# A change to a kernel

A Trainium2 kernel in Tile. Each change is traced through the code before it is run; then its result is given, and at the end why.

## The inputs

From the reference program:

~~~python
D_MODEL = 1024
BATCH = 1
SEQ = 512
DEPTH = 2
GRID_W = 64
CTX_LEN = 256
N_MIXERS = 4
HEAD_DIM = 64
GQA_HEADS = 16
GQA_KV_HEADS = 4
CONV_WIDTH = 31
DIFF_HEADS = 8
DIFF_V_DIM = 2 * HEAD_DIM
SWA_HEADS = 16
SWA_KV_HEADS = 4
WINDOW = 128
Q_BLOCK = 128
D_FF = 4 * D_MODEL
ROPE_THETA = 10000.0
EPS = 1e-6
NEG_INF = -1e30
kernel_name = 'hybrid_interleaved_dit_prefix_trunk'
_drawn_inputs = setup_inputs
def setup_inputs(seed: int = 0) -> dict:
    key = jax.random.key(seed)
    ks = iter(jax.random.split(key, 48))
    D = D_MODEL
    def nrm(shape, scale):
        return jax.random.normal(next(ks), shape, jnp.float32) * scale
    def gain(shape):
        return 1.0 + nrm(shape, 0.02)
    nA, nB, nC, nD = (_n_layers_of(m) for m in range(N_MIXERS))
    gqa_w = (GQA_HEADS + 2 * GQA_KV_HEADS) * HEAD_DIM
    swa_w = (SWA_HEADS + 2 * SWA_KV_HEADS) * HEAD_DIM
    return {
        'x': nrm((BATCH, SEQ, D), 1.0),
        'c': nrm((BATCH, D), 1.0),
        'ctx': nrm((BATCH, CTX_LEN, D), 1.0),
        'c_ctx': nrm((D,), 1.0),
        'norm1_g': gain((DEPTH, D)),
        'norm2_g': gain((DEPTH, D)),
        'mod_w': nrm((DEPTH, D, 6 * D), 0.5 * D ** -0.5),
        'mod_b': nrm((DEPTH, 6 * D), 0.02),
        'mlp_up': nrm((DEPTH, D, D_FF), D ** -0.5),
        'mlp_down': nrm((DEPTH, D_FF, D), D_FF ** -0.5),
        'gqa_w_qkv': nrm((nA, D, gqa_w), D ** -0.5),
        'gqa_q_g': gain((nA, HEAD_DIM)),
        'gqa_k_g': gain((nA, HEAD_DIM)),
        'gqa_w_o': nrm((nA, GQA_HEADS * HEAD_DIM, D), (GQA_HEADS * HEAD_DIM) ** -0.5),
        'conv_w_pw1': nrm((nB, D, 2 * D), D ** -0.5),
        'conv_b_pw1': nrm((nB, 2 * D), 0.02),
        'conv_w_dw': nrm((nB, CONV_WIDTH, D), CONV_WIDTH ** -0.5),
        'conv_b_dw': nrm((nB, D), 0.02),
        'conv_ln_g': gain((nB, D)),
        'conv_ln_b': nrm((nB, D), 0.02),
        'conv_w_pw2': nrm((nB, D, D), D ** -0.5),
        'conv_b_pw2': nrm((nB, D), 0.02),
        'diff_w_qkv': nrm((nC, D, 3 * DIFF_HEADS * DIFF_V_DIM), D ** -0.5),
        'diff_q_g': gain((nC, HEAD_DIM)),
        'diff_k_g': gain((nC, HEAD_DIM)),
        'diff_lam_q1': nrm((nC, HEAD_DIM), 0.1),
        'diff_lam_k1': nrm((nC, HEAD_DIM), 0.1),
        'diff_lam_q2': nrm((nC, HEAD_DIM), 0.1),
        'diff_lam_k2': nrm((nC, HEAD_DIM), 0.1),
        'diff_subln_g': gain((nC, DIFF_V_DIM)),
        'diff_w_o': nrm((nC, DIFF_HEADS * DIFF_V_DIM, D), (DIFF_HEADS * DIFF_V_DIM) ** -0.5),
        'swa_w_qkv': nrm((nD, D, swa_w), D ** -0.5),
        'swa_q_g': gain((nD, HEAD_DIM)),
        'swa_k_g': gain((nD, HEAD_DIM)),
        'swa_sink': nrm((nD, SWA_HEADS), 0.5),
        'swa_w_o': nrm((nD, SWA_HEADS * HEAD_DIM, D), (SWA_HEADS * HEAD_DIM) ** -0.5),
    }
def setup_inputs(seed=0):
    import zlib
    import numpy as np
    out = dict(_drawn_inputs(seed))
    spreads = {}
    factors = {'ctx': 5.129,
     'norm1_g': 8.0,
     'norm2_g': 4.345,
     'gqa_q_g': 8.0,
     'gqa_k_g': 8.0,
     'conv_b_pw1': 64.0,
     'conv_b_dw': 64.0,
     'conv_ln_g': 64.0,
     'conv_ln_b': 64.0,
     'conv_b_pw2': 64.0}
    for name, (base, spread) in spreads.items():
        noise = np.random.default_rng([zlib.crc32(name.encode()), seed]).standard_normal(out[name].shape)
        drawn = base * np.exp(spread * noise) if base else spread * noise
        out[name] = jnp.asarray(drawn.astype(out[name].dtype))
    for name, factor in factors.items():
        out[name] = (out[name] * factor).astype(out[name].dtype)
    return out
~~~

## The kernel

This version passes the check below. Parts that the changes do not touch are left out, as marked.

~~~python
from contextlib import ExitStack
import numpy as np
import concourse.bass as bass
import concourse.tile as tile
from concourse import mybir
from concourse._compat import with_exitstack
F32 = mybir.dt.float32
F32R = mybir.dt.float32r
AF = mybir.ActivationFunctionType
ALU = mybir.AluOpType
AX = mybir.AxisListType
PSUM = bass.MemoryType.PSUM
P = 128
D = 1024
NT = D // P
SEQ = 512
CTX = 256
DFF = 4096
HD = 64
NH = 16
NKV = 4
NKEY = CTX + SEQ
NKT = NKEY // P
TAPS = 31
PAD = TAPS // 2
EPS = 1e-6
NPH = 4
NGRP = D * NPH // P
NBLK = 7
SHUF = 2
OFFJ = 6
LASTD = 3
KVCUT = [2, 3, 4]
NU = 16
SPLIT = (3,)
POOLW = (11, 12, 13, 43, 44, 56)
WOT = ((4, 4, 0), (0, 0, 0))
FULL = [t for t in range(NKT) if t not in SPLIT]
B0 = 1
SHORT = (0, 1, 2, 4)
def taps_of(blocks):
    return [(NPH * sh + d + PAD, d, sh) for sh in range(-4, 5) for d in range(1 - NPH, NPH)
            if sh + 4 in blocks and 0 <= NPH * sh + d + PAD < TAPS]
ENDS = taps_of([0, 8])
ALL_ENDS = ENDS + taps_of([B0])
PAR = [("cc", 16), ("sel", 2), ("mask", 2), ("b01", 16), ("modb", 96), ("n1g", 16), ("n2g", 16), ("bpw1", 16), ("bdw", 8), ("lng", 8), ("lnb", 8), ("bpw2", 8), ("wend", NT * len(ALL_ENDS))]
POFF = {}
# ... lines 48 to 51 left out
NPAR = _o
HS = [slice(0, 256), slice(256, 512)]
CST = [("ident", P), ("cos", 4 * 32), ("sin", 4 * 32), ("qg", HD), ("kg", HD), ("i32", 32)]
COFF = {}
# ... lines 56 to 59 left out
NCST = _o
@with_exitstack
def trunk(ctx: ExitStack, tc: tile.TileContext, par, cst, xT, cT, modp, modt, wqkv, wo, up, down, pw1, wtoe, pw2, out):
    nc = tc.nc
    pers = ctx.enter_context(tc.tile_pool(name="pers", bufs=1))
    wraw = ctx.enter_context(tc.tile_pool(name="wraw", bufs=2))
    whl = ctx.enter_context(tc.tile_pool(name="whl", bufs=4))
    sm = ctx.enter_context(tc.tile_pool(name="sm", bufs=4))
    tp = ctx.enter_context(tc.tile_pool(name="tp", bufs=1))
    def tmp(n=512, dt=F32):
        return tp.tile([P, n], dt, tag="t", name="t", bufs=6)
    ps = ctx.enter_context(tc.tile_pool(name="ps", bufs=1, space=PSUM))
    rr = [0]
    def mm_bank():
        i = rr[0] % 5
        rr[0] += 1
        if i < 3:
            return ps.tile([P, 512], F32, tag="mm", name="mm", bufs=3)
        return ps.tile([P, 512], F32, tag="pv", name="pv", bufs=2)
    def sn_bank():
        return ps.tile([P, 512], F32, tag="sn", name="sn", bufs=3)
    def ms_bank():
        return ps.tile([P, 512], F32, tag="sn", name="sn", bufs=3)
    par_t = pers.tile([P, NPAR], F32, name="par_t")
    nc.sync.dma_start(par_t, par)
    def pcol(name, i=0, n=1):
        o, _ = POFF[name]
        return par_t[:, o + i:o + i + n]
    cst_t = pers.tile([P, NCST], F32, name="cst_t")
    ident = cst_t[:, 0:P]
    sel = pcol("sel", 0, 2)[0:4]
    ones = pers.tile([P, P], F32, name="ones")
    nc.vector.memset(ones, 1.0)
    inv_d = pers.tile([P, P], F32, name="inv_d")
    nc.vector.memset(inv_d, 1.0 / D)
    ones_r = pers.tile([P, P], F32R, name="ones_r")
    nc.scalar.copy(ones_r, ones)
    def act_set(name):
        tc.keep_in_program_order(nc.scalar.preload_act_table_set(name))
    act_set("natural_log_exp_and_others")
    sil = pers.tile([P, NT, 2], F32, name="sil")
    sil4 = pers.tile([P, NT * 4 + 96], F32R, name="sil4")
# ... lines 102 to 111 left out
    spare = [pers.tile([P, SEQ], F32, tag=f"{n}{j}", name="m2") for j in range(4, NT) for n in ("hh", "hl")]
    extra = [None, 0]
    def split_parts(raw, pos):
# ... lines 115 to 118 left out
        def part(i, eng=nc.gpsimd if pos in POOLW else nc.vector):
            hi = pool.tile([P, 1024], F32R, tag="whi", name="whi", bufs=4)
            lo = pool.tile([P, 1024], F32R, tag="wlo", name="wlo", bufs=4)
            r = raw[:, i * 1024:(i + 1) * 1024]
            nc.scalar.copy(hi, r)
            eng.tensor_tensor(out=lo, in0=r, in1=hi.bitcast(F32), op=ALU.subtract)
            res.append((hi, lo))
        def at(o, n):
            hi, lo = res[o // 1024]
            o %= 1024
            return hi[:, o:o + n], lo[:, o:o + n]
        return lambda *e: part(0, *e), lambda *e: part(1, *e), at
    def split(raw, pos):
        first, second, at = split_parts(raw, pos)
        first()
        second()
        return at
# ... lines 136 to 141 left out
    def mlp_order():
        seq = [("u", 0), ("u", 1)]
        for g in range(8):
            seq.append(("d", g))
            if g + 2 < 8:
                seq.append(("u", g + 2))
        return seq
    mlp_end = []
    def mlp_w(l):
        for kind, g in mlp_order():
            for i in range(2):
                wlist.append(up[l, 2 * g + i] if kind == "u" else down[l, g, i])
        mlp_end.append(len(wlist))
    mlp_w(0)
# ... lines 156 to 162 left out
    def w_load():
        raw = wraw.tile([P, 2048], F32, tag="raw", name="raw")
        nc.sync.dma_start(raw, wlist[wpos[0]])
        wpos[0] += 1
        return raw, wpos[0] - 1
    def w_fetch():
        if wpos[0] < len(wlist):
            wready.append(split(*w_load()))
    def w_next(ahead=1):
        while len(wready) < 1 + ahead and wpos[0] < len(wlist):
            w_fetch()
        return wready.pop(0)
    def w_prefetch(n):
        while len(wready) < n and wpos[0] < len(wlist):
            w_fetch()
    def rsqrt_small(v, n):
        s = sm.tile([P, 8], F32, tag="s1", name="s1")
        nc.scalar.activation(s[:, :n], v, AF.Ln)
        r0 = sm.tile([P, 8], F32, tag="s2", name="s2")
        nc.scalar.activation(r0[:, :n], s[:, :n], AF.Exp, scale=-0.5)
        t = sm.tile([P, 8], F32, tag="s3", name="s3")
        nc.vector.tensor_tensor(out=t[:, :n], in0=r0[:, :n], in1=r0[:, :n], op=ALU.mult)
        nc.vector.scalar_tensor_tensor(out=t[:, :n], in0=t[:, :n], scalar=-0.5, in1=v, op0=ALU.mult, op1=ALU.mult)
        r = sm.tile([P, 8], F32, tag="s4", name="s4")
        nc.vector.scalar_tensor_tensor(out=r[:, :n], in0=t[:, :n], scalar=1.5, in1=r0[:, :n], op0=ALU.add, op1=ALU.mult)
        return r
    def rstd_bcast(sqs, st, rb):
# ... lines 190 to 195 left out
        v = sm.tile([P, 8], F32, tag="s0", name="s0")
# ... lines 197 to 204 left out
    class SqAcc:
        def __init__(self, eng):
            self.t = [None, None]
            self.eng = eng
        def add(self, src, hf):
            s = tmp(256)
            nc.scalar.activation(s, src, AF.Square)
            if self.t[hf] is None:
                self.t[hf] = pers.tile([P, 256], F32, tag="sqa", name="sqa", bufs=4)
                self.eng.tensor_copy(self.t[hf], s)
            else:
                self.eng.tensor_tensor(out=self.t[hf], in0=self.t[hf], in1=s, op=ALU.add)
    def norm_half(sq, hf, A, B):
        if hf == 0:
            norm_half.sn = [sn_bank(), sn_bank()]
        rb = norm_half.sn[hf][:, 0:256]
        rstd_bcast([sq.t[hf]], norm_half.sn[hf][:, 256:258], rb)
        for j in range(NT):
            modulate(x[j][:, HS[hf]], rb, A(j), B(j), hh[j][:, HS[hf]], hl[j][:, HS[hf]], 256)
    def pair_gemm(evac, after, ticks=(0, 0, 0)):
# ... lines 225 to 240 left out
    def modulate(src, rb, A, B, hi, lo, n):
        t = tmp()
        nc.vector.scalar_tensor_tensor(out=t[:, :n], in0=src, scalar=A, in1=rb[:, :n], op0=ALU.mult, op1=ALU.mult)
        nc.scalar.activation(hi, t[:, :n], AF.Identity, bias=B)
        nc.vector.scalar_tensor_tensor(out=lo, in0=t[:, :n], scalar=B, in1=hi.bitcast(F32), op0=ALU.add, op1=ALU.subtract)
    def passes(acc, ahi, alo, bhi, blo, first, last):
        nc.tensor.matmul(acc, lhsT=ahi, rhs=bhi, start=first, stop=False)
        nc.tensor.matmul(acc, lhsT=ahi, rhs=blo, start=False, stop=False)
        nc.tensor.matmul(acc, lhsT=alo, rhs=bhi, start=False, stop=last)
    mcol = pers.tile([P, 12, NT], F32, name="mcol")
    gcol = pers.tile([P, 12, NT], F32, name="gcol")
    modi = {}
    sbc = pers.tile([P, D], F32, name="sbc")
    def mod_slot(l, v):
        return l * 6 + v
    mod_raw = []
    def mod_fetch():
        if len(mod_raw) + mod_pos[0] < len(mod_units):
            idx, b, i = mod_units[mod_pos[0] + len(mod_raw)]
            raw = wraw.tile([P, 1024], F32, tag="mraw", name="mraw", bufs=2)
            nc.sync.dma_start(raw, modt[idx, b, :, i * 1024:(i + 1) * 1024])
            mod_raw.append(raw)
    def mod_unit(raw, idx, b, i, pool):
        l, v = MODV[idx]
        s = mod_slot(l, v)
        if pool is not None:
            n = 1024
            nc.gpsimd.tensor_tensor(out=raw, in0=raw, in1=sbc, op=ALU.mult)
            while n > 32:
                n //= 2
                nc.gpsimd.tensor_tensor(out=raw[:, :n], in0=raw[:, :n], in1=raw[:, n:2 * n], op=ALU.add)
            o = idx * 128 + (2 * b + i) * 16
            nc.gpsimd.tensor_tensor(out=pool[:, o:o + 16], in0=raw[:, :16], in1=raw[:, 16:32], op=ALU.add)
            return
        part = sm.tile([P, 4], F32, tag="mp", name="mp")
# ... lines 276 to 283 left out
    def mod_final(l, v):
        s = mod_slot(l, v)
        mb = pcol("modb", l * 48 + v * 8, 8)
        nc.vector.tensor_tensor(out=mcol[:, s], in0=mcol[:, s], in1=mb, op=ALU.add)
        if v in (1, 4):
            g = pcol("n1g" if v == 1 else "n2g", l * 8, 8)
            nc.vector.scalar_tensor_tensor(out=gcol[:, s], in0=mcol[:, s], scalar=1.0, in1=g, op0=ALU.add, op1=ALU.mult)
    MODV = [(0, 2), (0, 3), (0, 4), (0, 5)] + [(1, v) for v in range(6)]
    mod_units = [(i, b, h) for i in range(10) for b in range(4) for h in range(2)]
    mod_pos = [0]
    def mod_run(k, pool=None):
        for _ in range(k):
            if mod_pos[0] < len(mod_units):
                while len(mod_raw) < 2 and len(mod_raw) + mod_pos[0] < len(mod_units):
                    mod_fetch()
                u = mod_units[mod_pos[0]]
                mod_pos[0] += 1
                mod_unit(mod_raw.pop(0), *u, pool)
                mod_fetch()
    def col(l, v, j):
        return mcol[:, mod_slot(l, v), j:j + 1]
    def acol(l, v, j):
        return gcol[:, mod_slot(l, v), j:j + 1]
    def relu2(mp, at, key, acc):
        r = tmp()
        nc.scalar.activation(r, acc, AF.Relu)
        ah = mp.tile([P, SEQ], F32R, tag="ah", name="ah", bufs=10)
        al = mp.tile([P, SEQ], F32R, tag="al", name="al", bufs=10)
        nc.scalar.activation(ah, r, AF.Square)
        a = tmp()
        nc.vector.tensor_tensor(out=a, in0=acc, in1=r, op=ALU.mult)
        nc.vector.tensor_tensor(out=al, in0=a, in1=ah.bitcast(F32), op=ALU.subtract)
        at[key] = (ah, al)
    def mlp(l, after):
        final = after is None
        sq = SqAcc(nc.vector)
        with tc.tile_pool(name=f"mlp{l}", bufs=1) as mp:
            at = {}
            extra[0], extra[1] = mp, mlp_end[l]
            for kind, g in mlp_order():
# ... lines 324 to 338 left out
                elif g < 7 or final:
                    for i in range(2):
                        w = w_next()
                        for m in range(4):
                            if m % 2 and l == 0:
                                mod_run(1)
                            j = i * 4 + m
                            parts = [slice(0, SEQ)]
                            if g == 7 and j == NT - 1:
                                parts = HS
                            for hs in parts:
                                acc = mm_bank()
                                for k in range(4):
# ... lines 352 to 355 left out
                                if g == 7:
                                    nc.sync.dma_start(out[:, j, hs], x[j][:, hs])
                else:
                    ws = [w_next(1), w_next(1)]
                    w_prefetch(2)
# ... lines 361 to 372 left out
    with ExitStack() as st0:
        ap = st0.enter_context(tc.tile_pool(name="ap", bufs=1))
        def mod_load(b, v, dst):
            res = []
            o = 0
            for t in dst:
                n = t.shape[1]
                nc.sync.dma_start(t, modp[b * 2 + v][:, o:o + n])
                res += [t[:, q:q + 512] for q in range(0, n, 512)]
                o += n
            return res
        def q4_pair():
            return [ap.tile([P, 1024], F32, tag="q4", name="mraw0", bufs=4) for _ in range(2)]
        mvq = {}
        def mod_prep(b, v, qs):
            for q in qs:
                raw = mraw0[b][v][q]
                hi = ap.tile([P, 512], F32R, tag="u", name="mhi", bufs=NU)
                lo = ap.tile([P, 512], F32R, tag="u", name="mlo", bufs=NU)
                nc.scalar.copy(hi, raw)
                eng = nc.vector if q % 2 or (b, v, q) == (0, 1, 2) else nc.gpsimd
                last = eng.tensor_tensor(out=lo, in0=raw, in1=hi.bitcast(F32), op=ALU.subtract)
                if eng is nc.gpsimd:
                    mvq["pool"] = last
                mvq[b, v, q] = hi, lo
        def mod_mv(b, v, qs):
            pr = mrow(b, v)[0:96]
            for q in qs:
                for e in range(2):
                    k = 2 * q + e
                    for i, w in enumerate(mvq[b, v, q]):
                        nc.tensor.matmul(pr, lhsT=sil4[:, 4 * k:4 * k + 96], rhs=w[:, e * 256:(e + 1) * 256],
                                         start=k == 0 and i == 0, stop=k == NT - 1 and i == 1)
        ab = pers.tile([P, 4, 2, 2, 2], F32, name="ab")
        kv_acc = [mm_bank() for _ in range(3)]
        def pv_bank():
            return ps.tile([P, 512], F32, tag="pv", name="pv", bufs=2)
        rbc = pv_bank()
        kv_acc.append(pv_bank())
        rr[0] = 5
        rbx = sn_bank()
        col_bank = sn_bank()
        row_bank = ms_bank()
        eps_t = pers.tile([P, 1], F32, name="eps_t")
        nc.vector.memset(eps_t, EPS)
        sh4 = pers.tile([P, 4 * 4 + 96], F32R, name="sh4")
        nc.gpsimd.memset(sh4[:, 16:].bitcast(F32), 0.0)
        def mrow(b, v):
            if v == 0 and b % 2:
                return col_bank[:, 256:512]
            return row_bank[:, v * 256:(v + 1) * 256]
        def mod_fin(b, v):
            rw = tmp()[0:4, 0:256]
            nc.scalar.copy(rw, mrow(b, v)[0:4])
            o = 8 + 8 * b + 4 * v
            for i in range(2):
                nc.tensor.matmul(col_bank[:, o + 2 * i:o + 2 * i + 2], lhsT=rw[:, i * P:(i + 1) * P], rhs=sel,
                                 start=True, stop=True)
            nc.vector.tensor_tensor(out=ab[:, b, v], in0=col_bank[:, o:o + 4].rearrange("p (i c) -> p i c", c=2),
                                    in1=pcol("b01", 4 * b + 2 * v, 2).unsqueeze(2).to_broadcast([P, 2, 2]), op=ALU.add)
            if v == 0:
                nc.vector.scalar_tensor_tensor(out=ab[:, b, 0], in0=ab[:, b, 0], scalar=1.0,
                                               in1=pcol("n1g", 2 * b, 2).unsqueeze(2).to_broadcast([P, 2, 2]),
                                               op0=ALU.add, op1=ALU.mult)
            else:
                nc.vector.tensor_scalar(out=ab[:, b, 1], in0=ab[:, b, 1], scalar1=-0.5, scalar2=None, op0=ALU.mult)
        def wide_rinv(acc, n, r):
            s = tmp()[:, :n]
            nc.scalar.activation(s, acc, AF.Ln, bias=eps_t)
            nc.scalar.activation(r, s, AF.Exp, scale=-0.5)
            t = tmp()[:, :n]
            nc.vector.tensor_tensor(out=t, in0=r, in1=r, op=ALU.mult)
            nc.vector.scalar_tensor_tensor(out=t, in0=acc, scalar=EPS, in1=t, op0=ALU.add, op1=ALU.mult)
            nc.vector.scalar_tensor_tensor(out=r, in0=t, scalar=-3.0, in1=r, op0=ALU.add, op1=ALU.mult)
            nc.vector.scalar_tensor_tensor(out=r, in0=acc, scalar=EPS, in1=r, op0=ALU.add, op1=ALU.mult)
        cx, cx2, x0 = [], [], []
        def load_c(i):
            t = ap.tile([P, 2 * CTX], F32, tag="u", name="cx", bufs=NU)
            nc.sync.dma_start(t, cT[:, i * 2 * CTX:(i + 1) * 2 * CTX])
            cx2.append(t)
            cx.extend([t[:, 0:CTX], t[:, CTX:2 * CTX]])
        def load_x(j):
            t = ap.tile([P, SEQ], F32, tag="kk", name="x0", bufs=8)
            nc.sync.dma_start(t, xT[:, j])
            x0.append(t)
        mraw0 = [[None, None] for _ in range(4)]
        raw0 = wraw.tile([P, 2048], F32, tag="raw", name="raw")
        early = [whl.tile([P, 1024], F32, tag=tag, name="m1", bufs=4) for tag in ("whi", "wlo")]
# ... lines 461 to 474 left out
        mraw0[0][1] = mod_load(0, 1, [wraw.tile([P, 1024], F32, tag="mraw", name="mraw", bufs=2) for _ in range(2)])
# ... lines 476 to 479 left out
        rbc_s = ap.tile([P, CTX], F32, name="rbc_s")
        rbx_s = ap.tile([P, SEQ], F32, tag="vt", name="rbx_s")
# ... lines 482 to 486 left out
        def targets(b, kinds="cx"):
            work = []
            for j in (2 * b, 2 * b + 1):
                if hh[j] is None:
                    hh[j] = pers.tile([P, SEQ], F32R, tag=f"hh{j}", name=f"hh{j}")
                    hl[j] = pers.tile([P, SEQ], F32R, tag=f"hl{j}", name=f"hl{j}")
                if "c" in kinds:
                    h = ap.tile([P, 2, CTX], F32R, tag="u", name="hc", bufs=NU)
                    hc[j] = h
                    work.append((cx[j], rbc_s, CTX, h[:, 0], h[:, 1], ab[:, b, 0, j % 2, 1:2], ab[:, b, 1, j % 2, 1:2]))
                work.append((x0[j], rbx_s, SEQ, hh[j], hl[j], ab[:, b, 0, j % 2, 0:1], ab[:, b, 1, j % 2, 0:1]))
            return sorted(work, key=lambda w: w[2])
        def scaled(b):
            for src, rb, n, hi, lo, A, B in targets(b):
                nc.scalar.activation(hi, src, AF.Identity, scale=A)
                nc.vector.scalar_tensor_tensor(out=lo, in0=src, scalar=A, in1=hi.bitcast(F32), op0=ALU.mult, op1=ALU.subtract)
        def shifted(b, kinds="cx"):
            work = targets(b, kinds)
            ts_ = []
            for src, rb, n, hi, lo, A, B in work:
                t = tmp()
                nc.scalar.activation(t[:, :n], src, AF.Identity, scale=A)
                ts_.append(t)
            for t, (src, rb, n, hi, lo, A, B) in zip(ts_, work):
                nc.vector.scalar_tensor_tensor(out=t[:, :n], in0=rb, scalar=B, in1=t[:, :n], op0=ALU.mult, op1=ALU.add)
            for t, (src, rb, n, hi, lo, A, B) in zip(ts_, work):
                nc.scalar.copy(hi, t[:, :n])
            for t, (src, rb, n, hi, lo, A, B) in zip(ts_, work):
                nc.vector.tensor_tensor(out=lo, in0=t[:, :n], in1=hi.bitcast(F32), op=ALU.subtract)
        def kv_gemm(b, ts_):
            for t in ts_:
                for j in (2 * b, 2 * b + 1):
                    w1, w2 = wkv[j // 4](j % 4 * 512, 512)
                    if t < 2:
                        a, c = hc[j][:, 0, t * P:(t + 1) * P], hc[j][:, 1, t * P:(t + 1) * P]
                    else:
                        a, c = hh[j][:, (t - 2) * P:(t - 1) * P], hl[j][:, (t - 2) * P:(t - 1) * P]
                    nc.tensor.matmul(kv_acc[t], lhsT=a, rhs=w1, start=j == 0, stop=False)
                    nc.tensor.matmul(kv_acc[t], lhsT=a, rhs=w2, start=False, stop=False)
                    nc.tensor.matmul(kv_acc[t], lhsT=c, rhs=w1, start=False, stop=False)
        tots = {}
        def squares(src, name):
            for s_ in src:
                if s_ is src[0]:
                    tots[name] = ap.tile([P, 512], F32, tag="u", name="tot", bufs=NU)
                    nc.scalar.activation(tots[name], s_, AF.Square)
                else:
                    sq = tmp()
                    nc.scalar.activation(sq, s_, AF.Square)
                    eng = nc.gpsimd if name == "c" else nc.vector
                    eng.tensor_tensor(out=tots[name], in0=tots[name], in1=sq, op=ALU.add)
                yield
        sqg = {"c": squares(cx2, "c"), "x": squares(x0, "x")}
        def sq_run(name, n):
            for _ in range(n):
                next(sqg[name], None)
        def stats():
            tot = tots["c"]
            for e in range(2):
                nc.tensor.matmul(rbc[:, :CTX], lhsT=inv_d, rhs=tot[:, e * CTX:(e + 1) * CTX], start=e == 0, stop=e == 1)
            nc.scalar.copy(mc, rbc[:, :CTX])
            tot = tots["x"]
            nc.tensor.matmul(rbx, lhsT=inv_d, rhs=tot, start=True, stop=True)
            nc.scalar.copy(mx, rbx)
        def stat_mms():
            tot = tots["c"]
            for t in range(2):
                for e in range(2):
                    nc.tensor.matmul(col_bank[:, t:t + 1], lhsT=tot[:, e * CTX + t * P:e * CTX + (t + 1) * P],
                                     rhs=inv_d[:, 0:1], start=e == 0, stop=e == 1)
            tot = tots["x"]
            for t in range(4):
                nc.tensor.matmul(col_bank[:, t + 2:t + 3], lhsT=tot[:, t * P:(t + 1) * P], rhs=inv_d[:, 0:1],
                                 start=True, stop=True)
        rcol = pers.tile([P, 8], F32, name="rcol")
        ecol = pers.tile([P, 8], F32, name="ecol")
        mc, mx = tmp(CTX), tmp()
        def stat_cols():
            v = sm.tile([P, 8], F32, tag="s0", name="s0")
            nc.vector.tensor_scalar(out=v[:, :NKT], in0=col_bank[:, 0:NKT], scalar1=EPS, scalar2=None, op0=ALU.add)
            nc.vector.tensor_scalar(out=ecol[:, :NKT], in0=v[:, :NKT], scalar1=EPS, scalar2=None, op0=ALU.mult)
            r = rsqrt_small(v[:, :NKT], NKT)
            nc.vector.tensor_copy(rcol[:, :NKT], r[:, :NKT])
        def sh_cols(b):
            s = sh4[:, 8 * b:8 * b + 8].rearrange("p (i q) -> p i q", q=4)
            nc.vector.tensor_copy(s[:, :, 0:2], ab[:, b, 1])
            nc.vector.tensor_tensor(out=s[:, :, 2:4], in0=ab[:, b, 1], in1=s[:, :, 0:2].bitcast(F32), op=ALU.subtract)
        def rinv_rows(rb, n, c):
            m = pcol("mask", c)
            l = ap.tile([P, 512], F32R, tag="u", name="lr", bufs=NU)
            nc.scalar.activation(l[0:68, :n], rb[0:68], AF.Identity, scale=m[0:68])
            nc.vector.scalar_tensor_tensor(out=l[64:68, :n], in0=rb[64:68], scalar=m[64:68],
                                           in1=l[64:68, :n].bitcast(F32), op0=ALU.mult, op1=ALU.subtract)
            return [l[0:68, t * P:(t + 1) * P] for t in range(n // P)]
        def shift_mm():
            for j in range(4):
                for i, w in enumerate(wkv[0](j * 512, 512)):
                    nc.tensor.matmul(row_bank[0:96], lhsT=sh4[:, 4 * j:4 * j + 96], rhs=w,
                                     start=j == 0 and i == 0, stop=j == 3 and i == 1)
        def shift_rows():
            s_r = ap.tile([P, 512], F32R, tag="u", name="sr", bufs=NU)
            nc.gpsimd.memset(s_r.bitcast(F32), 0.0)
            nc.scalar.copy(s_r[0:4], row_bank[0:4])
            nc.scalar.copy(s_r[64:68], row_bank[0:4])
            nc.vector.tensor_tensor(out=s_r[32:36], in0=row_bank[0:4], in1=s_r[0:4].bitcast(F32), op=ALU.subtract)
            return s_r
        ET = mybir.EngineType
        with tc.manual_schedule(engines={ET.PE, ET.Activation, ET.DVE, ET.Pool}):
            parts = split_parts(raw0, 0)
            wkv.append(parts[2])
            mod_prep(0, 0, range(4))
            mod_mv(0, 0, range(4))
            parts[0](nc.vector)
            mod_fin(0, 0)
            sq_run("c", 1)
            sq_run("x", 1)
            scaled(0)
            mod_prep(1, 0, range(4))
            kv_gemm(0, range(2))
            mod_mv(1, 0, range(4))
            kv_gemm(0, range(2, 3))
            sq_run("x", 1)
            parts[1](nc.gpsimd)
            mod_fin(1, 0)
            sq_run("c", 1)
            sq_run("x", 1)
            scaled(1)
            kv_gemm(0, range(3, 4))
            kv_gemm(1, range(4))
            sq_run("x", 1)
            sq_run("c", 1)
            sq_run("x", 2)
            sq_run("c", 1)
            sq_run("x", 2)
            mod_prep(2, 0, range(4))
            stats()
            mod_prep(2, 1, range(4))
            kv_acc.append(pv_bank())
            kv_acc.append(sn_bank())
            wide_rinv(mx, SEQ, rbx_s)
            wide_rinv(mc, CTX, rbc_s)
            parts = split_parts(*raw1)
            wkv.append(parts[2])
            parts[0](nc.gpsimd)
            kv_gemm(0, range(4, 5))
            mod_mv(2, 0, range(4))
            kv_gemm(0, range(5, 6))
            mod_fin(2, 0)
            mod_mv(2, 1, range(4))
            kv_gemm(1, range(4, 5))
            mod_fin(2, 1)
            kv_gemm(1, range(5, 6))
            shifted(2)
            mod_prep(0, 1, range(4))
            kv_gemm(2, range(2))
            mod_prep(1, 1, range(4))
            mod_mv(0, 1, range(4))
            kv_gemm(2, range(2, 3))
            mod_fin(0, 1)
            sh_cols(0)
            shifted(0, "x")
            mod_prep(3, 0, range(4))
            mod_mv(1, 1, range(4))
            kv_gemm(2, range(3, 4))
            mod_fin(1, 1)
            sh_cols(1)
            mod_prep(3, 1, range(4))
            mod_mv(3, 0, range(4))
            stat_mms()
            kv_gemm(2, range(4, 5))
            mod_fin(3, 0)
            shifted(1, "x")
            parts[1](nc.gpsimd)
            mod_mv(3, 1, range(4))
            kv_gemm(2, range(5, 6))
            mod_fin(3, 1)
            shift_mm()
            shifted(3)
            s_r = shift_rows()
            l_r = rinv_rows(rbc_s, CTX, 1) + rinv_rows(rbx_s, SEQ, 0)
            for i in range(2):
                dg = tmp()
                nc.vector.tensor_tensor(out=dg.rearrange("p (k q) -> p k q", k=4), in0=ident.unsqueeze(1).to_broadcast([P, 4, P]),
                                        in1=sil[:, 4 * i:4 * i + 4, 0:1].to_broadcast([P, 4, P]), op=ALU.mult)
                sb = sn_bank()
                nc.tensor.matmul(sb, lhsT=ones, rhs=dg, start=True, stop=True)
                nc.scalar.copy(sbc[:, i * 512:(i + 1) * 512], sb)
            kv_gemm(3, range(3))
            stat_cols()
            for t in range(NKT):
                if t == 3:
                    kv_gemm(3, range(3, NKT))
                nc.tensor.matmul(kv_acc[t], lhsT=l_r[t], rhs=s_r[0:68], start=False, stop=True)
        tq = ap.tile([P, 4, 2, HD], F32, name="tq")
        tk = ap.tile([P, 4, 2, HD], F32, name="tk")
        for t_, gname in ((tk, "kg"), (tq, "qg")):
            go = COFF[gname][0]
            for ci, cn in enumerate(("cos", "sin")):
                co = COFF[cn][0]
                for hf in range(2):
                    with tc.issue_after(mvq["pool"].ins):
                        nc.gpsimd.tensor_tensor(
                            out=t_[:, :, ci, hf * 32:(hf + 1) * 32],
                            in0=cst_t[:, co:co + 128].rearrange("p (t d) -> p t d", t=4),
# ... lines 691 to 693 left out
        def vview(t):
            return t.rearrange("p t (a b d) -> p t a b d", a=2, b=3)
        vt = ap.tile([P, len(FULL), 6 * HD], F32, tag="vt", name="vt")
        nc.gpsimd.memset(vview(vt)[:, :, :, 1, :], 1.0)
        if SPLIT:
            vh = ap.tile([P, len(SPLIT), 6 * HD], F32R, name="vh")
            vl = ap.tile([P, len(SPLIT), 6 * HD], F32R, name="vl")
            nc.gpsimd.memset(vview(vh)[:, :, :, 1, :].bitcast(F32), 1.0)
            nc.gpsimd.memset(vview(vl)[:, :, :, 1, :].bitcast(F32), 0.0)
        knat = []
        for t in range(NKT // 2):
            kt2 = ap.tile([P, 2, NKV, HD], F32, tag="u", name="knat", bufs=NU)
            knat += [kt2[:, 0], kt2[:, 1]]
        qnat = [ap.tile([P, NH * HD], F32, tag="q4", name="qnat", bufs=4).rearrange("p (h d) -> p h d", d=HD) for t in range(4)]
        k1 = [ap.tile([P, NKEY], F32R, tag="kk", name=f"k1_{i}", bufs=8) for i in range(NKV)]
        k2 = [ap.tile([P, NKEY], F32R, tag="kk", name=f"k2_{i}", bufs=8) for i in range(NKV)]
        def head_rstd(acc, nh, t):
            s = tmp()
            nc.scalar.activation(s[:, :nh * HD], acc[:, :nh * HD], AF.Square)
            ss = sm.tile([P, 8], F32, tag="s0", name="s0")
            nc.vector.tensor_reduce(out=ss[:, :nh], in_=s[:, :nh * HD].rearrange("p (h d) -> p h d", d=HD),
                                    op=ALU.add, axis=AX.X)
            nc.vector.tensor_scalar(out=ss[:, :nh], in0=ss[:, :nh], scalar1=1.0 / HD, scalar2=ecol[:, t:t + 1],
                                    op0=ALU.mult, op1=ALU.add)
            return rsqrt_small(ss[:, :nh], nh)
        def rope(acc, nh, tab, dst):
# ... lines 720 to 722 left out
            m = []
            for ci, (eng, src) in enumerate(((nc.vector, acc), (nc.gpsimd, raw))):
                t = raw if ci else tmp()
                tv = t[:, :n].rearrange("p (h d) -> p h d", d=HD)
                eng.tensor_tensor(out=tv, in0=src[:, :n].rearrange("p (h d) -> p h d", d=HD),
# ... lines 728 to 731 left out
        def scale_heads(dst, r, nh):
            return nc.gpsimd.tensor_tensor(out=dst, in0=dst, in1=r[:, :nh].unsqueeze(2).to_broadcast([P, nh, HD]), op=ALU.mult)
        def qkv_gemm(acc, hi_of, lo_of, ws):
            for half in range(2):
                for kk in range(4):
                    k = half * 4 + kk
                    w1, w2 = ws[half](kk * 512, 512)
                    nc.tensor.matmul(acc, lhsT=hi_of(k), rhs=w1, start=k == 0, stop=False)
                    nc.tensor.matmul(acc, lhsT=hi_of(k), rhs=w2, start=False, stop=False)
                    nc.tensor.matmul(acc, lhsT=lo_of(k), rhs=w1, start=False, stop=k == NT - 1)
        for t in range(NKT):
            acc = kv_acc[t]
            r = head_rstd(acc, NKV, t)
            if t < 2:
                nc.vector.tensor_tensor(out=knat[t], in0=acc[:, :256].rearrange("p (h d) -> p h d", d=HD),
                                        in1=kg.unsqueeze(1).to_broadcast([P, NKV, HD]), op=ALU.mult)
            else:
                rope(acc, NKV, tk[:, t - 2], knat[t])
            scale_heads(knat[t], r, NKV)
            vv = acc[:, 256:512].rearrange("p (a b d) -> p a b d", a=2, b=2)
            if t in FULL:
                nc.scalar.activation(vview(vt)[:, FULL.index(t), :, 0::2, :], vv, AF.Identity, scale=rcol[:, t:t + 1])
            else:
                for a in range(2):
                    h_, l_ = (vview(w)[:, SPLIT.index(t), a, 0::2, :] for w in (vh, vl))
# ... lines 757 to 759 left out
        def k_prep():
# ... lines 761 to 775 left out
            for kv in range(NKV):
                nc.gpsimd.memset(k2[kv][HD:HD + 2].bitcast(F32), 1.0)
        qs = {}
        nmx = {}
        dgs = {}
        qt = {}
        def q_prep(pr):
            tps = ms_bank()
            for tt in range(4):
                nc.tensor.transpose(out=tps[:, tt * P:(tt + 1) * P],
                                    in_=qnat[tt][:, 2 * pr:2 * pr + 2, :].rearrange("p h d -> p (h d)"),
                                    identity=ident)
            qt[pr] = ap.tile([P, SEQ], F32, tag="u", name="qt", bufs=NU)
            nc.scalar.copy(qt[pr], tps)
        def q_copy(pr, e):
            q1 = ap.tile([P, SEQ], F32R, tag="u", name="q1", bufs=NU)
            q2 = ap.tile([P, SEQ], F32R, tag="u", name="q2", bufs=NU)
            src = qt[pr][e * HD:(e + 1) * HD]
            nc.vector.tensor_copy(q2[0:HD], src)
            nc.scalar.copy(q1[0:HD], src)
            nc.vector.tensor_tensor(out=q1[HD:2 * HD], in0=src, in1=q2[0:HD].bitcast(F32), op=ALU.subtract)
            qs[2 * pr + e] = (q1, q2)
        def row_max(h, tt):
            q1, _ = qs[h]
            kv = h // 4
            if tt == 0:
                nmx[h] = sm.tile([P, 4, 2], F32, tag="nm", name="nm")
            for b in range(2):
                sn = sn_bank()
                nc.tensor.matmul(sn[:, :384], lhsT=q1[:, tt * P:(tt + 1) * P], rhs=k1[kv][:, b * 384:(b + 1) * 384],
                                 start=True, stop=True)
                nc.vector.tensor_reduce(out=nmx[h][:, tt, b:b + 1], in_=sn[:, :384], op=ALU.max, axis=AX.X)
        def max_diag(h):
            nm = sm.tile([P, 4], F32, tag="nn", name="nn")
            nc.vector.tensor_reduce(out=nm, in_=nmx.pop(h), op=ALU.max, axis=AX.X, negate=True)
            dg = tmp(512, F32R)
            nc.vector.tensor_tensor(
                out=dg.rearrange("p (t q) -> p t q", t=4), in0=ident.unsqueeze(1).to_broadcast([P, 4, P]),
                in1=nm.unsqueeze(2).to_broadcast([P, 4, P]), op=ALU.mult)
            return dg
        def max_row(h, dg):
            mb = ms_bank()
            nc.tensor.matmul(mb, lhsT=ones_r, rhs=dg, start=True, stop=True)
            nc.scalar.copy(qs[h][1][HD:HD + 1], mb[HD:HD + 1])
# ... lines 820 to 838 left out
        def scores(h, t):
            q1, q2 = qs[h]
            kv = h // 4
            s = ps.tile([P, 512], F32, tag="mm", name="mm", bufs=3)
            nc.tensor.matmul(s, lhsT=k1[kv][:, t * P:(t + 1) * P], rhs=q1, start=True, stop=False)
            nc.tensor.matmul(s, lhsT=k2[kv][0:HD + 1, t * P:(t + 1) * P], rhs=q2[0:HD + 1], start=False, stop=True)
            p_ = ap.tile([P, SEQ], F32, tag="u", name="pp", bufs=NU)
# ... lines 846 to 848 left out
            hl_ = whl.tile([P, 1024], F32R, tag="whi" if SPLIT.index(t) % 2 else "wlo", name="phl")
            nc.scalar.activation(hl_[:, 0:512], s, AF.Exp, scale=1.0 / 8.0)
            return p_, hl_
        def split_p(p_, hl_):
            if hl_ is not None:
                nc.vector.tensor_tensor(out=hl_[:, 512:1024], in0=p_, in1=hl_[:, 0:512].bitcast(F32), op=ALU.subtract)
        def weigh(h, t, pv, p_, hl_):
            kv = h // 4
            i = (kv // 2 * 3 + kv % 2) * HD
            if hl_ is None:
                f = FULL.index(t)
                nc.tensor.matmul(pv, lhsT=vt[:, f, i:i + P], rhs=p_, start=t == 0, stop=t == NKT - 1)
            else:
                f = SPLIT.index(t)
                passes(pv, vh[:, f, i:i + P], vl[:, f, i:i + P], hl_[:, 0:512], hl_[:, 512:1024], t == 0, t == NKT - 1)
        opair = {}
        tasks = {}
        def later(g, fn):
            tasks.setdefault(g, []).append(fn)
        def finish(g, h, pv):
            qs.pop(h)
            e = h % 2
            if e == 0:
                opair[0] = [ap.tile([P, SEQ], F32, tag="u", name=n, bufs=NU) for n in ("dn", "ou")]
# ... lines 873 to 877 left out
            if e == 1:
                j = h // 2
                rd = ap.tile([P, SEQ], F32, tag="u", name="rd", bufs=NU)
                def recip():
                    nc.scalar.activation(rd, dn, AF.Ln)
                    nc.scalar.activation(rd, rd, AF.Exp, scale=-1.0)
                def newton():
                    nc.vector.tensor_tensor(out=dn, in0=dn, in1=rd, op=ALU.mult)
                    nc.vector.scalar_tensor_tensor(out=rd, in0=dn, scalar=-2.0, in1=rd, op0=ALU.add, op1=ALU.mult)
                def scale():
                    nc.vector.scalar_tensor_tensor(out=ou, in0=ou, scalar=-1.0, in1=rd, op0=ALU.mult, op1=ALU.mult)
                def hi():
                    nc.scalar.copy(hh[j], ou)
                def lo():
                    fin[0] = nc.vector.tensor_tensor(out=hl[j], in0=ou, in1=hh[j].bitcast(F32), op=ALU.subtract)
                last = h == NH - 1
                for k, fn in enumerate((recip, newton, scale, hi, lo)):
                    later(g if last else g + 1 + k, fn)
        fin = [None]
        mparts = tmp(384)
        pend = {}
        pvs = {}
        with tc.manual_schedule(engines={mybir.EngineType.PE, mybir.EngineType.Activation, mybir.EngineType.DVE}):
            for g in range(NH * NKT + 3):
                h, t = divmod(g, NKT)
                if h < NH:
                    if t == 0:
                        pvs[h] = ps.tile([P, 512], F32, tag="pv", name="pv", bufs=2)
# ... lines 906 to 926 left out
                if t == 2 and h < NH:
                    with tc.issue_after(last_scale.ins):
                        mod_run(2 if h % 4 == 0 and h < 12 else 1 if h < 13 else 0, mparts)
                if g == NH * NKT - 12:
                    w_prefetch(1)
# ... lines 932 to 938 left out
    def proj_residual(l, v, after):
        sq = SqAcc(nc.vector)
        for half in range(2):
            def evac(i, hf, acc):
                j = half * 4 + i
                hs = HS[hf]
                nc.vector.scalar_tensor_tensor(out=x[j][:, hs], in0=acc, scalar=col(l, v, j), in1=x[j][:, hs],
                                               op0=ALU.mult, op1=ALU.add)
                sq.add(x[j][:, hs], hf)
            pair_gemm(evac, (lambda hf: after(sq, hf)) if half else None, WOT[half] if l == 0 else (0, 0, 0))
    def norm_mlp(l):
        return lambda sq, hf: norm_half(sq, hf, lambda j: acol(l, 4, j), lambda j: col(l, 3, j))
    def norm_conv(sq, hf):
        norm_half(sq, hf, lambda j: acol(1, 1, j), lambda j: col(1, 0, j))
    xp = ctx.enter_context(tc.tile_pool(name="xp", bufs=1))
    x = [xp.tile([P, SEQ], F32, name=f"x{j}") for j in range(NT)]
# ... lines 955 to 959 left out
    with ExitStack() as st1:
        cp = st1.enter_context(tc.tile_pool(name="cp", bufs=1))
        act_set("sigmoid_and_others")
        gb = sm.tile([P, 8], F32, tag="gb", name="gb", bufs=1)
        nc.vector.tensor_tensor(out=gb, in0=mcol[:, mod_slot(1, 2)], in1=pcol("bpw2", 0, 8), op=ALU.mult)
        wt = cp.tile([P, NGRP, NBLK * NPH], F32, name="wt")
# ... lines 966 to 968 left out
        zsum = cp.tile([P, SEQ], F32, name="zsum")
        cb = cp.tile([P, SEQ], F32, name="cb")
        qs = cp.tile([P, SEQ], F32, name="qs")
        ds_ = cp.tile([P, SEQ], F32, name="ds_")
        inv_h = cp.tile([P, P], F32, name="inv_h")
        nc.gpsimd.memset(inv_h, 2.0 / D)
        i32 = cst_t[:, COFF["i32"][0]:COFF["i32"][0] + 32]
        def end_taps(j, dst):
            src = ugs[j].rearrange("p (s i) -> p s i", s=NPH)
            dst = dst.rearrange("p (s i) -> p s i", s=NPH)
            for n, (k, d, sh) in enumerate(ALL_ENDS if j in SHORT else ENDS):
                so = slice(max(0, -d), NPH - max(0, d))
                si = slice(so.start + d, so.stop + d)
                io = slice(max(0, -sh), P - max(0, sh))
                ii = slice(io.start + sh, io.stop + sh)
                nc.vector.scalar_tensor_tensor(out=dst[:, so, io], in0=src[:, si, ii], scalar=pcol("wend", j * len(ALL_ENDS) + n),
                                               in1=dst[:, so, io], op0=ALU.mult, op1=ALU.add)
        def conv(j):
            u = us[j]
            cv = ps.tile([P, 512], F32, tag="pv", name="pv", bufs=2)
# ... lines 989 to 992 left out
            zj = cp.tile([P, SEQ], F32, name=f"z{j}")
            off = None
            if j >= OFFJ:
                off = cp.tile([P, SEQ], F32, tag="off", name="off", bufs=2)
                nc.vector.tensor_scalar(out=off, in0=cb, scalar1=-1.0, scalar2=None, op0=ALU.mult)
                end_taps(j, off)
            for gq in range(4):
                tz = cp.tile([P, NBLK, P], F32, tag="tz", name="tz", bufs=5)
                b0 = 1 if j in SHORT else 0
                nc.vector.tensor_tensor(
                    out=tz[:, b0:].rearrange("p b (s c) -> p (b s) c", s=NPH),
# ... lines 1004 to 1009 left out
            for s in range(NPH):
                for gq in range(4):
                    ch = slice(gq * 32, (gq + 1) * 32)
                    dst, src = zj[ch, s * P:(s + 1) * P], cvs[gq][s * 32:(s + 1) * 32, gq * P:(gq + 1) * P]
                    if last and gq < LASTD:
                        nc.vector.scalar_tensor_tensor(out=dst, in0=src, scalar=pcol("bdw", j)[ch],
                                                       in1=off[ch, s * P:(s + 1) * P], op0=ALU.add, op1=ALU.add)
                    else:
                        nc.scalar.activation(dst, src, AF.Identity, bias=pcol("bdw", j)[ch])
                if last and s % 2:
# ... lines 1020 to 1022 left out
            if j < 4:
                if j == 0:
                    nc.gpsimd.tensor_copy(zsum, zj)
                else:
                    nc.gpsimd.tensor_tensor(out=zsum, in0=zsum, in1=zj, op=ALU.add)
                if j == 3:
                    m = ms_bank()
# ... lines 1030 to 1036 left out
        def center(j, hf, off=None):
            hs = HS[hf]
            if off is None:
                nc.vector.tensor_tensor(out=z[j][:, hs], in0=z[j][:, hs], in1=cb[:, hs], op=ALU.subtract)
            else:
                ch = slice(LASTD * 32 if j == NT - 1 else 0, P)
                nc.vector.tensor_tensor(out=z[j][ch, hs], in0=z[j][ch, hs], in1=off[ch, hs], op=ALU.add)
            s = tmp(256)
            nc.scalar.activation(s, z[j][:, hs], AF.Square)
            if j == 0:
                nc.vector.tensor_copy(qs[:, hs], s)
                nc.vector.tensor_copy(ds_[:, hs], z[j][:, hs])
            else:
                nc.vector.tensor_tensor(out=ds_[:, hs], in0=ds_[:, hs], in1=z[j][:, hs], op=ALU.add)
                nc.vector.tensor_tensor(out=qs[:, hs], in0=qs[:, hs], in1=s, op=ALU.add)
        for j in range(NT):
            if j == 0:
                accs4 = pair_gemm(None, None)
            if j < 2:
                accs = accs4[2 * j:2 * j + 2]
            else:
                w = w_next()
                accs = [mm_bank() for _ in range(2)]
# ... lines 1060 to 1064 left out
            u = cp.tile([P, 4, P + 8], F32, tag="u", name="u", bufs=3)
            nc.gpsimd.memset(u[:, :, 0:4], 0.0)
            nc.gpsimd.memset(u[:, :, P + 4:], 0.0)
            ug = cp.tile([P, SEQ], F32, tag="ug", name="ug", bufs=3)
            nc.vector.scalar_tensor_tensor(out=ug, in0=accs[0], scalar=pcol("bpw1", j), in1=sg, op0=ALU.add, op1=ALU.mult)
            ugs.append(ug)
            for gq in range(4):
                for s in range(NPH):
                    dst, src = u[s * 32:(s + 1) * 32, gq, 4:P + 4], ug[gq * 32:(gq + 1) * 32, s * P:(s + 1) * P]
                    if gq < SHUF:
                        nc.scalar.copy(dst, src)
                    else:
                        nc.gpsimd.tensor_copy(dst, src)
            us.append(u)
# ... lines 1079 to 1085 left out
        for hf in range(2):
# ... lines 1087 to 1091 left out
            var = cp.tile([P, 256], F32, name=f"var{hf}")
            nc.vector.scalar_tensor_tensor(out=var, in0=eq[:, hs], scalar=EPS, in1=m2, op0=ALU.add, op1=ALU.subtract)
            r0 = cp.tile([P, 256], F32, name=f"r0_{hf}")
# ... lines 1095 to 1116 left out
def _layout(inp):
    f = np.float32
    a = {k: np.asarray(v) for k, v in inp.items()}
    def cols(v):
        return np.ascontiguousarray(v.reshape(-1, P).T)
    par = np.zeros((P, NPAR), f)
    def put(name, v):
        o, w = POFF[name]
        par[:, o:o + w] = v
# ... lines 1126 to 1140 left out
    par[:4, POFF["sel"][0]:POFF["sel"][0] + 2] = np.tile(np.eye(2, dtype=f), (2, 1))
    for o in (0, 32, 64):
        par[o:o + 4, POFF["mask"][0]:POFF["mask"][0] + 2] = np.tile(np.eye(2, dtype=f), (2, 1))
    rows = SEQ // 64
    row = np.repeat(np.arange(rows, dtype=f), 64)
    col = np.tile(np.arange(64, dtype=f), rows)
# ... lines 1147 to 1154 left out
    def fm(v):
        return np.ascontiguousarray(v.T.reshape(NT, P, -1).transpose(1, 0, 2))
    def ktile(w, n):
        kt = w.shape[0] // P
        return w.reshape(kt, P, -1, n).transpose(2, 1, 0, 3).reshape(-1, P, kt * n)
# ... lines 1160 to 1172 left out
    cst[:, COFF["i32"][0]:] = np.tile(np.eye(32, dtype=f), (NPH, 1))
# ... lines 1174 to 1190 left out
_ORDER = ["par", "cst", "xT", "cT", "modp", "modt", "wqkv", "wo", "up", "down", "pw1", "wtoe", "pw2"]
def kernel(**inputs):
# ... lines 1193 to 1197 left out
    for name in _ORDER:
        v = lay[name]
        arrays[f"in_{name}_dram"] = v
        args.append(nc.dram_tensor(f"in_{name}_dram", v.shape, mybir.dt.from_np(v.dtype), kind="ExternalInput").ap())
    args.append(nc.dram_tensor("out_0_dram", (P, NT, SEQ), F32, kind="ExternalOutput").ap())
# ... lines 1203 to 1208 left out
~~~

## The check

Each version is built for the chip and then run in the instruction-level simulator with its race detector on. The run must end, and the outputs must be finite and agree with the reference within bounds. A version can fail by a data race, a semaphore race, a deadlock, NaN or inf, wrong values, a read of memory that it has not written, or a refusal by the build. The simulator fills memory that was never written with NaN and refuses most reads of bytes that still belong to an earlier tile. Tile gives a tile its slot at its first write; tiles of one tag take their slots in the order in which the code first writes them, while other ready work may be reordered; a deadlock over slots is found when the kernel is built.

## Change 1, to the kernel above

~~~diff
--- before.py
+++ after.py
@@ -420,7 +420,8 @@
         def mrow(b, v):
             if v == 0 and b % 2:
                 return col_bank[:, 256:512]
-            return row_bank[:, v * 256:(v + 1) * 256]
+            o = 0 if (b, v) == (3, 1) else v * 256
+            return row_bank[:, o:o + 256]
         def mod_fin(b, v):
             rw = tmp()[0:4, 0:256]
             nc.scalar.copy(rw, mrow(b, v)[0:4])
@@ -633,37 +634,39 @@
             kv_gemm(0, range(5, 6))
             mod_fin(2, 0)
             mod_mv(2, 1, range(4))
+            mod_prep(0, 1, range(4))
             kv_gemm(1, range(4, 5))
             mod_fin(2, 1)
             kv_gemm(1, range(5, 6))
             shifted(2)
-            mod_prep(0, 1, range(4))
+            mod_mv(0, 1, range(4))
+            mod_prep(3, 0, range(4))
             kv_gemm(2, range(2))
-            mod_prep(1, 1, range(4))
-            mod_mv(0, 1, range(4))
+            mod_prep(3, 1, range(4))
             kv_gemm(2, range(2, 3))
             mod_fin(0, 1)
             sh_cols(0)
-            shifted(0, "x")
-            mod_prep(3, 0, range(4))
+            mod_mv(3, 0, range(4))
+            kv_gemm(2, range(3, 4))
+            mod_fin(3, 0)
+            mod_prep(1, 1, range(4))
+            mod_mv(3, 1, range(4))
+            parts[1](nc.gpsimd)
+            kv_gemm(2, range(4, 5))
+            mod_fin(3, 1)
             mod_mv(1, 1, range(4))
-            kv_gemm(2, range(3, 4))
+            shifted(3)
+            kv_gemm(2, range(5, 6))
             mod_fin(1, 1)
             sh_cols(1)
-            mod_prep(3, 1, range(4))
-            mod_mv(3, 0, range(4))
+            shift_mm()
             stat_mms()
-            kv_gemm(2, range(4, 5))
-            mod_fin(3, 0)
-            shifted(1, "x")
-            parts[1](nc.gpsimd)
-            mod_mv(3, 1, range(4))
-            kv_gemm(2, range(5, 6))
-            mod_fin(3, 1)
-            shift_mm()
-            shifted(3)
+            shifted(0, "x")
             s_r = shift_rows()
             l_r = rinv_rows(rbc_s, CTX, 1) + rinv_rows(rbx_s, SEQ, 0)
+            kv_gemm(3, range(3))
+            shifted(1, "x")
+            stat_cols()
             for i in range(2):
                 dg = tmp()
                 nc.vector.tensor_tensor(out=dg.rearrange("p (k q) -> p k q", k=4), in0=ident.unsqueeze(1).to_broadcast([P, 4, P]),
@@ -671,8 +674,6 @@
                 sb = sn_bank()
                 nc.tensor.matmul(sb, lhsT=ones, rhs=dg, start=True, stop=True)
                 nc.scalar.copy(sbc[:, i * 512:(i + 1) * 512], sb)
-            kv_gemm(3, range(3))
-            stat_cols()
             for t in range(NKT):
                 if t == 3:
                     kv_gemm(3, range(3, NKT))
~~~

### Trace

1. The diff, in order.
 - `mrow`: (3, 1) moves from `row_bank[:, 256:512]` to `row_bank[:, 0:256]` (tag `sn`).
 - `mod_prep(0, 1)` moves before `shifted(2)`; `mod_mv(0, 1)` comes right after `shifted(2)`.
 - `mod_prep(3, 0)` and `mod_prep(3, 1)` come before `mod_fin(0, 1)`; `mod_mv(3, 0)` comes after `sh_cols(0)`. All use tag `u`, `NU = 16` slots.
 - `mod_prep(1, 1)`, `mod_mv(3, 1)`, `parts[1]` and `mod_mv(1, 1)` follow; `parts[1]` uses tags `whi`/`wlo`.
 - `shift_mm`, `stat_mms`, `shifted(0, "x")`, `shifted(1, "x")`, `kv_gemm(3, range(3))` and `stat_cols` are reordered around the `sbc` loop.

2. Does the new `mrow` mix two accumulations? `mod_mv` issues 16 matmuls in one run on PE, the first with `start`. The Trainium skill's PSUM page says a start clears the bits of the whole bank in the written quadrants, not the data. Group (0, 1) is complete before (3, 1) starts, and (3, 1) is complete before (1, 1). `mod_fin(3, 1)` reads columns 0:256 through the same `mrow`. `shift_mm` rewrites the whole bank only after `mod_fin(1, 1)` has copied its row. The values are sound.

3. Are the moved readers still fed? `shift_mm` reads `sh4` columns 0..15, written by `sh_cols(0)` and `sh_cols(1)`, both earlier; columns from 16 are memset. `kv_gemm(3, ...)` needs the second half of `wkv[1]`, made by `parts[1](nc.gpsimd)` earlier. `stat_cols` reads `col_bank[:, 0:6]` after `stat_mms`. Nothing is missing. The raw tile placement in lines 461 to 474 is left out and is not judged.

4. Now the `u` slots. One `mod_prep` writes 4 `mhi` and 4 `mlo`, 8 tiles, each held until its `mod_mv`. Others: 4 `cx`, 2 `tot`, and `hc[j]` until `kv_gemm(b, t < 2)`.
 Up to `mod_prep(2, 0)`: `cx2[0]` and `cx2[1]` are finished by `scaled(0)`, `scaled(1)` and their squares; `hc0..3` are finished. Four stay: `cx2[2]`, `cx2[3]`, `tot` c, `tot` x.
 `mod_prep(2, 0)` makes 12, and `mod_prep(2, 1)` asks for 20. Does that already stop? ACT stalls inside it, but PE proceeds through `stats` and `kv_gemm(0, range(4, 5))` to `mod_mv(2, 0)`, which needs only ACT work queued earlier. Eight slots return, so exceeding 16 is harmless there.

5. `mod_prep(0, 1)` new place: 12 live plus 8. The excess needs `mod_mv(2, 1)`. PE reaches it after the `mod_fin(2, 0)` matmuls, whose `rw` copy precedes `mod_prep(0, 1)` on ACT. It resolves.
 `shifted(2)` adds `hc4`, `hc5` and frees `cx2[2]`. `mod_prep(3, 0)` waits at most for `mod_mv(0, 1)`, which PE reaches after the `mod_fin(2, 1)` matmuls; that `rw` copy is also earlier on ACT. It resolves.

6. `mod_prep(3, 1)`: after `kv_gemm(2, range(2))` frees `hc4`, `hc5`, the live tiles are `cx2[3]` (read in `shifted(3)`), `tot` c and `tot` x (read in `stat_mms`), and 8 of (3, 0): 11. Five slots are free: hi0, lo0, hi1, lo1, hi2. The sixth, lo2, and then hi3 and lo3 have none.
 Who frees one? `cx2[3]` and the `tot` tiles are last read later still, so `mod_mv(3, 0)` must. PE order is `kv_gemm(2, range(2))`, `kv_gemm(2, range(2, 3))`, `mod_fin(0, 1)`, `mod_mv(3, 0)`.
 `mod_fin(0, 1)` multiplies `lhsT=rw`, written by `nc.scalar.copy(rw, mrow(b, v)[0:4])`. On ACT that copy stands behind `nc.scalar.copy(hi, raw)` for q = 3 of (3, 1).

7. Can ACT pass the stuck copy? The block is `tc.manual_schedule` with `ET.PE, ET.Activation, ET.DVE, ET.Pool`, so all four follow code order, and tiles of one tag take slots in written order. The cycle: hi3 on ACT waits for a slot; the slot waits for `mod_mv(3, 0)`; PE waits in `mod_fin(0, 1)` for `rw`; `rw` waits behind hi3.
 Contrast with the old order: `mod_prep(1, 1)` was followed on PE by `mod_mv(0, 1)` with no `mod_fin` between, and each later prep stood after the `mod_fin` that preceded the freeing `mod_mv`. The difference is real.

8. Weighing: bank use and reader order hold. The slot cycle is met on every schedule that keeps code order, with three tiles too many, and would be found while building, before any value is computed. The forecast is a deadlock over tag `u`.

Verdict before the run: it deadlocks (chance of passing: 5 in 100).

### Result

The version deadlocked.

~~~text
DeadlockException: Deadlock detected!
Tile raw_1041 (needed by I-1042, InstDMACopy from kernel.py::165) is waiting for a slot of tag 'raw' (without tag= or offset=, a tile's tag is its name) of pool 'wraw' (bufs=2); all of that tag's slots are held by raw_1031, raw_164.
Tile vt_881 (needed by I-882, InstMemset from kernel.py::698) is waiting for a slot of tag 'vt' (without tag= or offset=, a tile's tag is its name) of pool 'ap' (bufs=1); all of that tag's slots are held by rbx_s_182.
Tile mraw_1615 (needed by I-1616, InstDMACopy from kernel.py::261) is waiting for a slot of tag 'mraw' (without tag= or offset=, a tile's tag is its name) of pool 'wraw' (bufs=2); all of that tag's slots are held by mraw_1604, mraw_1606.
Tile mlo_605 (needed by I-607, InstTensorTensor from kernel.py::394) is waiting for a slot of tag 'u' of pool 'ap' (bufs=16); all of that tag's slots are held by cx_150, mhi_568, mhi_572, mhi_576, mhi_580, mhi_596, mhi_600, mhi_604, mlo_569, mlo_573, mlo_577, mlo_581, mlo_597, mlo_601, tot_231, tot_233.
If the tiles on a line above must be live at the same time, raise bufs= for their tag or give some of them another tag.
  line 1204, in kernel: with tile.TileContext(nc) as tc:
~~~

## Trying a fix

Step 6 found it: mlo_605 is lo2 of (3, 1), and the 16 holders are cx_150, tot_231, tot_233, the eight tiles 568 to 581 of (3, 0) and five of (3, 1). The repair puts `mod_prep(3, 1, range(4))` behind `mod_fin(0, 1)` and `mod_mv(3, 0, range(4))`.

~~~diff
--- before.py
+++ after.py
@@ -643,9 +643,9 @@
             mod_prep(3, 0, range(4))
             kv_gemm(2, range(2))
-            mod_prep(3, 1, range(4))
             kv_gemm(2, range(2, 3))
             mod_fin(0, 1)
             sh_cols(0)
             mod_mv(3, 0, range(4))
+            mod_prep(3, 1, range(4))
             kv_gemm(2, range(3, 4))
             mod_fin(3, 0)
~~~

The `rw` copy of (0, 1) now precedes the prep on ACT, so PE reaches `mod_mv(3, 0)` and returns eight slots. `mod_prep(1, 1)` then wants 19 slots, three too many, but `mod_mv(3, 1)` needs only earlier ACT work, the `rw` copy of (3, 0) included. `shifted(3)` reaches at most 13. The later order, never yet run, and the left-out placement of raw tiles remain the risk; a pass is likely. Chance of passing: 87 in 100.

The patched version passed the check.

The patched version passed, as forecast; it was not run on a chip. The patch cures the fault and keeps the change's order apart from one line: (3, 1) is no longer prepared ahead of `mod_fin(0, 1)`. Directly behind `sh_cols(0)` should do as well, though that order was not run, since `mod_mv` issues only on PE and each engine's order would be the same. The pass gives no measured slot counts for `mod_prep(1, 1)` or `shifted(3)`.

## Why change 1 failed

The rule is that tiles of one tag are first written in code order, as the check states, and a slot returns only after its tile's last use, here its last reader. With the engines in manual order, the reader that is to free a needed slot must therefore not wait on work queued behind a write that waits for one. Before the change, `mod_prep(3, 1, range(4))` stood after `mod_fin(1, 1)`, with `mod_mv(3, 0, range(4))` next and no `mod_fin` between.

On a chip. The build stops while the instructions are being ordered, so no program exists and nothing reaches a chip.

The trace in hindsight. The forecast was right. Steps 6 and 7 decided it, and both hold: step 6 counts the tiles down to the one that finds no slot, and step 7 shows why none is released. The run also bears out steps 4 and 5, since the earlier demands above 16 were passed before the build stopped. Steps 2 and 3 argue that the values hold; the failing version computed none, but the patched version, which keeps the new `mrow` and the other moves, passed. Step 3 set aside the raw tile placement in left-out lines, and the verdict did not rest on it.

To carry over. When a step that writes tiles, or a last reader of them, is moved, count the live tiles of the tag against `bufs`. If the count exceeds `bufs`, check that the readers which free the needed slots do not wait, directly or through another result, on work that must come after a stalled write, as work queued behind it on an engine in manual order does.
